# A change to a kernel

A Trainium2 kernel in Tile. Each change is traced through the code before it is run; then its result is given, and at the end why.

## The inputs

From the reference program:

~~~python
D_MODEL = 2048
BATCH = 1
SEQ = 256
DEPTH = 2
GRID_W = 64
MIX_WIDTH = D_MODEL
HALF = MIX_WIDTH // 2
HEAD_DIM = 128
NA_HEADS = HALF // HEAD_DIM
NA_WIN_ROWS_MAX = 8
NA_WIN_COLS = 16
HG_HEADS = HALF // HEAD_DIM
HG_EXPAND = 128
HG_FDIM = HG_HEADS * HG_EXPAND
HG_VDIM = HALF // HG_HEADS
HG_CHUNK = 64
POOL_WINDOWS = (2, 4, 8, 16)
POOL_GROUPS = len(POOL_WINDOWS)
POOL_GROUP_DIM = HALF // POOL_GROUPS
GQA_Q_HEADS = HALF // HEAD_DIM
GQA_KV_HEADS = 2
KV_W = GQA_KV_HEADS * HEAD_DIM
Q_BLOCK = 128
ROPE_THETA = 10000.0
FFN_HIDDEN = -(-8 * D_MODEL // (3 * 256)) * 256
AB_IN = 3 * HALF + 2 * HG_FDIM + HG_FDIM + 2 * HALF
CD_IN = HALF + HALF + 2 * KV_W
N_AB = (DEPTH + 1) // 2
N_CD = DEPTH // 2
DN_ALPHA = (2 * DEPTH) ** 0.25
DN_BETA = (8 * DEPTH) ** -0.25
LN_EPS = 1e-5
RMS_EPS = 1e-6
kernel_name = "hybrid_natten_hgrn2_pool_gqa_encoder"
_drawn_inputs = setup_inputs
def setup_inputs(seed: int = 0) -> dict:
    key = jax.random.key(seed)
    ks = jax.random.split(key, 19)
    n = jax.random.normal
    f32 = jnp.float32
    return {
        "x": n(ks[0], (BATCH, SEQ, D_MODEL), f32),
        "ab_w_in": n(ks[1], (N_AB, D_MODEL, AB_IN), f32) * D_MODEL ** -0.5,
        "ab_w_out": n(ks[2], (N_AB, MIX_WIDTH, D_MODEL), f32) * (MIX_WIDTH ** -0.5 * DN_BETA),
        "na_rpb": 0.1 * n(ks[3], (N_AB, NA_HEADS, 2 * NA_WIN_ROWS_MAX - 1, 2 * NA_WIN_COLS - 1), f32),
        "hg_lb_logits": 0.5 * n(ks[4], (N_AB, HG_FDIM), f32),
        "hg_norm_w": 1.0 + 0.1 * n(ks[5], (N_AB, HALF), f32),
        "cd_w_in": n(ks[6], (N_CD, D_MODEL, CD_IN), f32) * D_MODEL ** -0.5,
        "cd_w_out": n(ks[7], (N_CD, MIX_WIDTH, D_MODEL), f32) * (MIX_WIDTH ** -0.5 * DN_BETA),
        "pool_w": n(ks[8], (N_CD, POOL_GROUPS, POOL_GROUP_DIM, POOL_GROUP_DIM), f32) * POOL_GROUP_DIM ** -0.5,
        "pool_scale": 1.0 + 0.1 * n(ks[9], (N_CD, HALF), f32),
        "d_q_norm": 1.0 + 0.1 * n(ks[10], (N_CD, HEAD_DIM), f32),
        "d_k_norm": 1.0 + 0.1 * n(ks[11], (N_CD, HEAD_DIM), f32),
        "ln_mix_g": 1.0 + 0.1 * n(ks[12], (DEPTH, D_MODEL), f32),
        "ln_mix_b": 0.02 * n(ks[13], (DEPTH, D_MODEL), f32),
        "ffn_w_gate": n(ks[14], (DEPTH, D_MODEL, FFN_HIDDEN), f32) * D_MODEL ** -0.5,
        "ffn_w_up": n(ks[15], (DEPTH, D_MODEL, FFN_HIDDEN), f32) * D_MODEL ** -0.5,
        "ffn_w_down": n(ks[16], (DEPTH, FFN_HIDDEN, D_MODEL), f32) * (FFN_HIDDEN ** -0.5 * DN_BETA),
        "ln_ffn_g": 1.0 + 0.1 * n(ks[17], (DEPTH, D_MODEL), f32),
        "ln_ffn_b": 0.02 * n(ks[18], (DEPTH, D_MODEL), f32),
    }
def setup_inputs(seed=0):
    import zlib
    import numpy as np
    out = dict(_drawn_inputs(seed))
    spreads = {}
    factors = {'na_rpb': 8.0, 'hg_norm_w': 3.546, 'd_q_norm': 8.0, 'd_k_norm': 8.0, 'pool_scale': 2.727}
    for name, (base, spread) in spreads.items():
        noise = np.random.default_rng([zlib.crc32(name.encode()), seed]).standard_normal(out[name].shape)
        drawn = base * np.exp(spread * noise) if base else spread * noise
        out[name] = __import__('jax').numpy.asarray(drawn.astype(out[name].dtype))
    for name, factor in factors.items():
        out[name] = (out[name] * factor).astype(out[name].dtype)
    return out
~~~

## The kernel

This version passes the check below. Parts that the changes do not touch are left out, as marked.

~~~python
import math
from contextlib import ExitStack
import numpy as np
import concourse.bass as bass
import concourse.tile as tile
from concourse import mybir
from concourse._compat import with_exitstack
from concourse.masks import make_identity
F32 = mybir.dt.float32
F32R = mybir.dt.float32r
I32 = mybir.dt.int32
AF = mybir.ActivationFunctionType
ALU = mybir.AluOpType
PSUM = bass.MemoryType.PSUM
P = 128
T = 256
NT = T // P
D = 2048
KT = D // P
NCH = 512
HEADS = 8
HID = 5632
NHC = HID // NCH
GRID_W = 64
NA_COLS = 16
POOL_WINDOWS = (2, 4, 8, 16)
EDGE = max(POOL_WINDOWS) // 2
LEVELS = (1, 2, 4, 8, 16, 32, 64)
ALPHA = 4.0 ** 0.25
LN_EPS = 1e-5
RMS_EPS = 1e-6
QSCALE = 128 ** -0.5
FILL = -3.0e38
A_Q, A_K, A_V, H_Q, H_FF, H_FB, H_I, H_G = (8 * i for i in range(8))
def ab_plan():
    def chunk(kind, i):
        if kind in ("g", "v"):
            return [(H_G if kind == "g" else A_V) + 4 * i + a for a in range(4)]
        first, second = {"hgz": (H_FF, H_FB), "hgq": (H_Q, H_I), "qk": (A_Q, A_K)}[kind]
        return [first + 2 * i, first + 2 * i + 1, second + 2 * i, second + 2 * i + 1]
    return [((kind, i), chunk(kind, i)) for kind, i in AB_ORDER]
def cd_plan():
    return [
        ("kv", list(range(16, 20))),
        (("q", 0), list(range(8, 12))),
        (("c", 0), list(range(0, 4))),
        (("q", 1), list(range(12, 16))),
        (("c", 1), list(range(4, 8))),
    ]
AB_ORDER = (('hgz', 0), ('hgq', 0), ('hgz', 1), ('hgq', 1), ('g', 0), ('v', 0), ('qk', 0), ('qk', 1), ('hgz', 2), ('hgq', 2), ('hgz', 3), ('hgq', 3), ('v', 1), ('qk', 2), ('qk', 3), ('g', 1))
AB_OUT_GROUPS = (2, 0, 1, 3)
CD_OUT_GROUPS = (2, 0, 1, 3)
FIRST_STEP = 5
HELD = 6
FREE = 7
PHASES = ((0, 1, 2), (3, 4, 5, 6), (7, 8, 9, 10))
@with_exitstack
def trunk(ctx: ExitStack, tc: tile.TileContext, a, out):
    nc = tc.nc
    mult, add, sub = ALU.mult, ALU.add, ALU.subtract
    cp = ctx.enter_context(tc.tile_pool(name="cp", bufs=1))
    wp = ctx.enter_context(tc.tile_pool(name="wp", bufs=1))
    ap_ = ctx.enter_context(tc.tile_pool(name="acts", bufs=1))
    sm = ctx.enter_context(tc.tile_pool(name="sm", bufs=4))
    ps = ctx.enter_context(tc.tile_pool(name="ps", bufs=1, space=PSUM))
    mhalf = cp.tile([P, 32], F32, name="mhalf")[:, :8]
    nc.gpsimd.memset(mhalf, -0.5)
    ident = cp.tile([P, P], F32, name="ident")
    make_identity(nc, ident)
    def acc():
        return ps.tile([P, NCH], F32, tag="acc", name="acc", bufs=3)
    def trp():
        return ps.tile([P, NCH], F32, tag="tr", name="tr", bufs=2)
    def mxp():
        return ps.tile([P, NCH], F32, tag="mx", name="mx", bufs=3)
    def transpose(o, src, eye):
        return nc.tensor.transpose(o, src, eye)
    def split(hi, lo, src):
        nc.scalar.copy(hi, src)
        nc.vector.tensor_tensor(lo, src, hi.bitcast(F32), op=sub)
    pending = []
    rings = [(wp, 6)]
    turn = [0]
    def open_ring(pool, bufs):
        rings.append((pool, bufs))
        turn[0] = -12
    ahead = []
    held = [0]
    last_load = [None]
    first = [True]
    def load_half(src, between=()):
        behind = ahead if held[0] > 0 else ()
        held[0] -= 1
        slots = [r for r in rings for _ in range(r[1])]
        pool, bufs = rings[0] if turn[0] < 0 else slots[turn[0] * 3 % len(slots) if len(slots) % 3 else turn[0] % len(slots)]
        turn[0] += 1
        with tc.high_priority(offset=400):
            raw = wp.tile([P, 2, NCH], F32, tag="raw", name="raw", bufs=4)
            hi = pool.tile([P, 2, NCH], F32R, tag="whi", name="whi", bufs=bufs)
            lo = pool.tile([P, 2, NCH], F32R, tag="wlo", name="wlo", bufs=bufs)
            parts = 1 + len(between)
            n = 2 // parts
            for i in range(parts):
                if i:
                    between[i - 1]()
                s = slice(i * n, (i + 1) * n)
                load = nc.sync.dma_start(raw[:, s, :], src[:, s, :])
                if first[0]:
                    tc.keep_in_program_order(load)
                last_load[0] = load.ins
                with ExitStack() as order:
                    for ins in behind:
                        order.enter_context(tc.issue_after(ins))
                    split(hi[:, s, :], lo[:, s, :], raw[:, s, :])
        return hi, lo
    def mm_chunk(halves, lhs, outs, tok_major=False, after=None, before=None):
        n = len(halves)
        loaded = []
        def step():
            if next(pending[0], None) is None:
                pending.pop()
        def mms(i, tok, pin=False):
            hi, lo = loaded[i]
            k0 = halves[i][1]
            for kk in range(2):
                xh, xl = lhs(tok, k0 + kk)
                first = i == 0 and kk == 0
                last = i == n - 1 and kk == 1
                mm3(outs[tok], (xh, xl), (hi[:, kk, :], lo[:, kk, :]), first, last, pin)
        if tok_major:
            for i, (src, _) in enumerate(halves):
                if pending and i >= FREE:
                    held[0] = 1
                loaded.append(load_half(src))
            for tok in range(NT):
                for i in range(n):
                    if pending and i >= FIRST_STEP:
                        step()
                    mms(i, tok, True)
                    if pending and tok == 0:
                        held[0] = HELD
                while pending:
                    step()
                if after:
                    after(tok)
        else:
            for i, (src, _) in enumerate(halves):
                loaded.append(load_half(src, before(i) if before else ()))
                for tok in range(NT):
                    mms(i, tok)
            if after:
                for tok in range(NT):
                    after(tok)
    def rstd_of(var, n, scale=None, eps=LN_EPS):
        r = sm.tile([P, 8], F32, tag="rstd", name="rstd", bufs=6)
        if scale is None:
            nc.vector.tensor_scalar(r[:, :n], var, eps, None, op0=add)
        else:
            nc.vector.tensor_scalar(r[:, :n], var, scale, eps, op0=mult, op1=add)
        nc.gpsimd.tensor_tensor(r[:, :n], r[:, :n], mhalf[:, :n], op=ALU.pow)
        return r
    def new_xT():
        xh = [ap_.tile([P, KT, P], F32R, tag=f"xTh{t}", name=f"xTh{t}") for t in range(NT)]
        xl = [ap_.tile([P, KT, P], F32R, tag=f"xTl{t}", name=f"xTl{t}") for t in range(NT)]
        return xh, xl
    def new_yT():
        yh = ap_.tile([P, 4, T], F32R, tag="yTh", name="yTh", bufs=4)
        yl = ap_.tile([P, 4, T], F32R, tag="yTl", name="yTl", bufs=4)
        return yh, yl
    def x_lhs(xT):
        return lambda tok, k: (xT[0][tok][:, k, :], xT[1][tok][:, k, :])
    def y_lhs(groups):
        def f(tok, k):
            g = groups[k // 4]
            s = slice(tok * P, (tok + 1) * P)
            return g[0][:, k % 4, s], g[1][:, k % 4, s]
        return f
    def transpose4(src, hi, lo):
        t = trp()
        for k in range(4):
            transpose(t[:, k * P : (k + 1) * P], src[:, k * P : (k + 1) * P], ident)
        v = t.rearrange("p (k t) -> p k t", k=4)
        split(hi, lo, v)
    def split_tile(pool, shape, src, tag, bufs=1):
        hi = pool.tile(shape, F32R, tag=tag + "h", name=tag + "h", bufs=bufs)
        lo = pool.tile(shape, F32R, tag=tag + "l", name=tag + "l", bufs=bufs)
        if src is not None:
            split(hi, lo, src)
        return hi, lo
    def mm3(o, lhs, rhs, start, stop, pin=False):
        for n, (a, b) in enumerate(((1, 0), (0, 0), (0, 1))):
            ins = nc.tensor.matmul(o, lhs[a], rhs[b], start=start and n == 0, stop=stop and n == 2)
            if pin:
                tc.keep_in_program_order(ins)
    def at(pair, *ix):
        return pair[0][ix], pair[1][ix]
    def residual_tools(res, gam, bet, betT):
        stats = [sm.tile([P, 4, 6], F32, tag=f"st{t}", name=f"st{t}", bufs=1) for t in range(NT)]
        def evac(tok, n, psum, start, last):
            r = res[tok][:, n * NCH : (n + 1) * NCH]
            if start:
                nc.vector.scalar_tensor_tensor(r, r, ALPHA, psum, op0=mult, op1=add)
            else:
                nc.vector.tensor_tensor(r, r, psum, op=add)
            if last:
                nc.vector.bn_stats(stats[tok][:, n, :], r)
        def norm(tok, xT=None, out_rows=None):
            mv = sm.tile([P, 2], F32, tag="mv", name="mv", bufs=2)
            nc.vector.bn_aggr(mv, stats[tok])
            rstd = rstd_of(mv[:, 1:2], 1)
            def cols(j):
                s = slice(j * NCH, (j + 1) * NCH)
                return res[tok][:, s], gam[:, s], bet[:, s]
            def centre(j):
                r, g, _ = cols(j)
                return nc.vector.scalar_tensor_tensor(r, r, mv[:, 0:1], g, op0=sub, op1=mult)
            def scale(j):
                r, _, b = cols(j)
                return nc.vector.scalar_tensor_tensor(r, r, rstd[:, 0:1], b, op0=mult, op1=add)
            def store(j):
                nc.sync.dma_start(out_rows[tok * P : (tok + 1) * P, j * NCH : (j + 1) * NCH], cols(j)[0])
            if out_rows is None:
                for j in range(4):
                    dve = centre(j)
                for j in range(4):
                    r = cols(j)[0]
                    act = nc.scalar.activation(r, r, AF.Copy, scale=rstd[:, 0:1])
                ahead[:] = [dve.ins, act.ins]
                pending.append(flip(tok, xT))
            else:
                for j in (3, 0, 1):
                    tc.keep_in_program_order(centre(j))
                r, _, b = cols(3)
                nc.scalar.activation(r, r, AF.Copy, scale=rstd[:, 0:1])
                nc.gpsimd.tensor_tensor(r, r, b, op=add)
                for j in (0, 1, 2):
                    if j == 2:
                        tc.keep_in_program_order(centre(j))
                    tc.keep_in_program_order(scale(j))
                    store(j)
                store(3)
        def flip(tok, xT):
            for j in range(4):
                s = slice(j * NCH, (j + 1) * NCH)
                r = res[tok][:, s]
                with tc.high_priority(offset=1000):
# ... lines 247 to 249 left out
                    for part in range(2):
                        for k in range(4):
                            hi, lo = xT[0][tok][:, 4 * j + k, :], xT[1][tok][:, 4 * j + k, :]
                            tk, bk = t[:, k * P : (k + 1) * P], betT[:, 4 * j + k : 4 * j + k + 1]
                            if part == 0:
                                nc.scalar.activation(hi, tk, AF.Identity, bias=bk)
                            else:
                                nc.vector.scalar_tensor_tensor(lo, tk, bk, hi.bitcast(F32), op0=add, op1=sub)
                nc.gpsimd.tensor_tensor(r, r, bet[:, s], op=add)
                yield j
        return evac, norm
    def load_gb(pool, i, which):
        g = pool.tile([P, D], F32, tag="gam", name="gam", bufs=1)
        b = pool.tile([P, D], F32, tag="bet", name="bet", bufs=1)
        nc.sync.dma_start(g, a[f"ln_{which}_g"][i : i + 1, :].to_broadcast([P, D]))
        nc.sync.dma_start(b, a[f"ln_{which}_b"][i : i + 1, :].to_broadcast([P, D]))
        bT = pool.tile([P, 64], F32, tag="betT", name="betT", bufs=1)[:, :KT]
        nc.sync.dma_start(bT, a[f"ln_{which}_bT"][i])
        return g, b, bT
    def out_proj(w, order, groups, res, gb):
        evac, norm = residual_tools(res, *gb)
        lhs = y_lhs(groups)
        xT = new_xT()
        for n in range(4):
            outs = [acc() for _ in range(NT)]
            halves = [(w[n, 2 * g + i], 4 * g + 2 * i) for g in order for i in range(2)]
            def after(tok):
                with tc.high_priority(offset=1000 if n == 3 else 0):
                    evac(tok, n, outs[tok], True, True)
                    if n == 3:
                        norm(tok, xT)
            mm_chunk(halves, lhs, outs, tok_major=(n == 3), after=after)
        return xT
    def ffn(fp, layer, xT, res, gb, last):
        evac, norm = residual_tools(res, *gb)
        lhs = x_lhs(xT)
        new = None if last else new_xT
        nxt = [None]
        for pi, chunks in enumerate(PHASES):
            groups = {}
            for c in chunks:
                first = pi == 0 and c == 0
                gouts = [acc() for _ in range(NT)]
                sil = {}
                def silu(tok):
                    sil[tok] = fp.tile([P, NCH], F32, tag="sil", name="sil", bufs=3)
                    nc.scalar.activation(sil[tok], gouts[tok], AF.Silu)
                mm_chunk([(a[f"gate{layer}"][c, i], 2 * i) for i in range(8)], lhs, gouts, tok_major=first, after=silu)
                uouts = [acc() for _ in range(NT)]
                groups[c] = new_yT()
                def gated(tok):
                    nc.vector.tensor_tensor(sil[tok], sil[tok], uouts[tok], op=mult)
                    s = slice(tok * P, (tok + 1) * P)
                    transpose4(sil[tok], groups[c][0][:, :, s], groups[c][1][:, :, s])
                mm_chunk([(a[f"up{layer}"][c, i], 2 * i) for i in range(8)], lhs, uouts, after=gated)
            end = pi == len(PHASES) - 1
            if end and not last:
                nxt[0] = new_xT()
            gl = [groups[c] for c in chunks]
            for n in range(4):
                outs = [acc() for _ in range(NT)]
                halves = [(a[f"down{layer}"][n, 2 * c + i], 4 * ci + 2 * i) for ci, c in enumerate(chunks) for i in range(2)]
                def after(tok):
                    with tc.high_priority(offset=1000 if end and n == 3 else 0):
                        evac(tok, n, outs[tok], pi == 0, end)
                        if end and n == 3:
                            norm(tok, nxt[0], out if last else None)
                mm_chunk(halves, y_lhs(gl), outs, tok_major=(end and n == 3), after=after)
        return nxt[0]
    def attend(pool, probs, v_of):
        pts = []
        for p in probs:
            t = trp().rearrange("p (k q) -> p k q", k=NT)
            for kt in range(NT):
                for qt in range(NT):
                    transpose(t[:, kt, qt * P : (qt + 1) * P], p[:, qt, kt * P : (kt + 1) * P], ident)
            pts.append(split_tile(pool, [P, NT, T], t, "pt", 2))
        o = mxp().rearrange("p (h q) -> p h q", h=2)
        for h, pt in enumerate(pts):
            for kt in range(NT):
                mm3(o[:, h, :], v_of(h, kt), at(pt, slice(None), kt), kt == 0, kt == NT - 1)
        return o
    def exp_rows(pool, src, nm):
        e = pool.tile([P, NT, T], F32, tag="e", name="e", bufs=2)
        z = sm.tile([P, NT], F32, tag="z", name="z")
        for qt in range(NT):
            nc.scalar.activation(e[:, qt, :], src[:, qt, :], AF.Exp, bias=nm[:, qt : qt + 1], accum_out=z[:, qt : qt + 1])
        rz = sm.tile([P, NT], F32, tag="rz", name="rz")
        nc.vector.reciprocal(rz, z)
        for qt in range(NT):
            nc.vector.tensor_scalar(e[:, qt, :], e[:, qt, :], rz[:, qt : qt + 1], None, op0=mult)
        return e
    def ab_mixer(mp, xT, yT):
        def load_x(i):
            if i % 2:
                return ()
            x0 = mp.tile([P, NT, 4, P], F32, tag=("nat", "nat", "att", "obn")[i // 2], name="x0", bufs=2 - i // 4)
            s = slice(2 * i, 2 * i + 4)
            def part(tok):
                with tc.high_priority(offset=400):
                    tc.keep_in_program_order(nc.sync.dma_start(x0[:, tok], a["xT"][tok, :, s, :]))
                    split(xT[0][tok][:, s, :], xT[1][tok][:, s, :], x0[:, tok])
# ... lines 352 to 356 left out
        masks = mp.tile([P, len(LEVELS) + 1, P], I32, name="masks", bufs=1)
        colmask = mp.tile([P, GRID_W], F32, name="colmask", bufs=1)
        normw = mp.tile([P, HEADS * P], F32, name="normw", bufs=1)
        lg, ex, rs, lbp, lb, om = (sm.tile([P, HEADS], F32, name=n, bufs=1) for n in ("lg", "ex", "rs", "lbp", "lb", "om"))
        def constants_in():
            first[0] = False
            with tc.issue_after(last_load[0]):
                nc.sync.dma_start(lg, a["lb_logits"])
                nc.sync.dma_start(masks, a["level_masks"])
                nc.sync.dma_start(normw, a["hg_norm_w"][0:1, :].to_broadcast([P, HEADS * P]))
                nc.sync.dma_start(colmask, a["col_mask"])
            nc.vector.tensor_tensor(ex, lg, lg, op=sub)
            nc.scalar.activation(ex, ex, AF.Exp)
            nc.vector.reciprocal(rs, ex)
            nc.vector.tensor_tensor(lbp, ex, rs, op=mult)
            nc.vector.tensor_tensor(lb, lbp, lbp, op=sub)
            nc.vector.tensor_scalar(om, lb, -1.0, 1.0, op0=mult, op1=add)
        lhs = x_lhs(xT)
        obn, hg, vn = {}, {}, {}
        def pair(tag, bufs=2):
            return mp.tile([P, 2, T], F32, tag=tag, name=tag, bufs=bufs)
        def nat(outs, scale=None):
            t = mp.tile([P, NT, NCH], F32, tag="nat", name="nat", bufs=2)
            for tok in range(NT):
                if scale is None:
                    nc.scalar.copy(t[:, tok, :], outs[tok])
                else:
                    nc.scalar.activation(t[:, tok, :256], outs[tok][:, :256], AF.Copy, scale=scale)
                    nc.scalar.copy(t[:, tok, 256:], outs[tok][:, 256:])
            return t
        def pairT(t, col):
            q = trp().rearrange("p (h t) -> p h t", h=2)
            for h in range(2):
                for tok in range(NT):
                    transpose(
                        q[:, h, tok * P : (tok + 1) * P], t[:, tok, col + h * P : col + (h + 1) * P], ident
                    )
            return q
# ... lines 395 to 409 left out
        def hgq(i, outs):
            st = hg.pop(i)
            Pf, Pb, kf, kb = st["Pf"], st["Pb"], st["kf"], st["kb"]
            t = mp.tile([P, NT, 256], F32, tag="nat", name="natq", bufs=2)
            v = mp.tile([P, NT, 256], F32, tag="hv", name="hv", bufs=1)
# ... lines 415 to 425 left out
            att = mp.tile([P, 2, 4, P], F32, tag="att", name="att", bufs=1)
            def scores(kk, qq, cross):
                m = mxp().rearrange("p (g t) -> p g t", g=4)
                for h in range(2):
# ... lines 430 to 439 left out
            def mask(l):
                return masks[:, l : l + 1, :].to_broadcast([P, 4, P])
            for l, m in enumerate(LEVELS + (P,)):
                def cut(x, which):
                    return x.rearrange("p h (b w m) -> p (h b) w m", w=2, m=m)[:, :, which, :]
# ... lines 445 to 458 left out
                    def total(x, which, e):
                        return cut(x, which)[:, :, e : e + 1].to_broadcast([P, g, m])
# ... lines 461 to 478 left out
            ss = sm.tile([P, 4], F32, tag="ss", name="ss")
            j = mp.tile([P, P], F32, tag="junk", name="junk", bufs=1)
# ... lines 481 to 485 left out
            if i % 2 == 0:
                obn[i // 2] = mp.tile([P, NT, NCH], F32, tag="obn", name="obn", bufs=1)
# ... lines 488 to 501 left out
        def gate(j, outs):
            for tok in range(NT):
                sg = mp.tile([P, NCH], F32, tag="gsg", name="gsg", bufs=1)
                nc.scalar.activation(sg, outs[tok], AF.Sigmoid)
                nc.vector.tensor_tensor(sg, sg, outs[tok], op=mult)
                nc.vector.tensor_tensor(sg, sg, obn[j][:, tok, :], op=mult)
                s = slice(tok * P, (tok + 1) * P)
                transpose4(sg, yT[2 + j][0][:, :, s], yT[2 + j][1][:, :, s])
        def vals(j, outs):
            vn[j] = split_tile(mp, [P, NT, NCH], None, "av")
            for tok in range(NT):
                split(vn[j][0][:, tok, :], vn[j][1][:, tok, :], outs[tok])
        def natten(i, outs):
# ... lines 515 to 518 left out
            for h in range(2):
                bias = mp.tile([P, NT, T], F32, tag="bias", name="bias", bufs=2)
# ... lines 521 to 529 left out
            for h in range(2):
                bias = biases[h]
                s_ps = mxp().rearrange("p (q k) -> p q k", q=NT)
                for qt in range(NT):
                    q = at(qT, slice(None), h, slice(qt * P, (qt + 1) * P))
                    mm3(s_ps[:, qt, :], q, at(kT, slice(None), h), True, True)
                mx = sm.tile([P, NT], F32, tag="mx", name="mx")
                for qt in range(NT):
                    nc.vector.tensor_tensor_reduce(
# ... lines 539 to 542 left out
                        scalar=FILL,
                        op0=add,
                        op1=ALU.max,
                        accum_out=mx[:, qt : qt + 1],
                    )
                nm = sm.tile([P, NT], F32, tag="nm", name="nm")
                nc.vector.tensor_scalar(nm, mx, -1.0, None, op0=mult)
                probs.append(exp_rows(mp, bias, nm))
            col = [((2 * i + h) % 4) * P for h in range(2)]
            o = attend(mp, probs, lambda h, kt: at(vn[i // 2], slice(None), kt, slice(col[h], col[h] + P)))
            g, k0 = i // 2, 2 * (i % 2)
            split(yT[g][0][:, k0 : k0 + 2, :], yT[g][1][:, k0 : k0 + 2, :], o)
        do = {"hgz": hgz, "hgq": hgq, "g": gate, "v": vals, "qk": natten}
        for c, ((kind, i), _) in enumerate(ab_plan()):
            outs = [acc() for _ in range(NT)]
            mm_chunk([(a["ab_in"][c, n], 2 * n) for n in range(8)], lhs, outs, before=load_x if c == 0 else None)
            if c == 0:
                constants_in()
            do[kind](i, outs)
    def cd_mixer(mp, xT, yT):
        cc = mp.tile([P, NT, P], F32, name="cc", bufs=1)
        sn = mp.tile([P, NT, P], F32, name="sn", bufs=1)
        nc.sync.dma_start(cc, a["rope_cos"])
        nc.sync.dma_start(sn, a["rope_sin"])
        nw = {}
        for n in ("q", "k"):
            nw[n] = mp.tile([P, P], F32, name=f"nw{n}", bufs=1)
            nc.sync.dma_start(nw[n], a[f"d_{n}_norm"][0:1, :].to_broadcast([P, P]))
        nc.vector.tensor_scalar(nw["q"], nw["q"], QSCALE, None, op0=mult)
        pscale = mp.tile([P, 64], F32, name="pscale", bufs=1)[:, :8]
        nc.sync.dma_start(pscale, a["pool_scale"])
        rcount = mp.tile([P, 4, 2, EDGE], F32, name="rcount", bufs=1)
        nc.sync.dma_start(rcount, a["rcount"])
        band = mp.tile([P, 4, NT, T], F32R, name="band", bufs=1)
        for g in range(0, 4, 2):
            s = slice(g, g + 2)
            raw = wp.tile([P, 2, NT, T], F32, tag="raw", name="braw", bufs=4)
            nc.sync.dma_start(raw, a["band"][:, s])
            nc.scalar.copy(band[:, s], raw)
        lhs = x_lhs(xT)
        st = {}
        def normed(src, nh, w, tok):
            ss = sm.tile([P, 4], F32, tag="ss", name="ss")
            j = mp.tile([P, P], F32, tag="junk", name="junk", bufs=1)
# ... lines 587 to 589 left out
            x = mp.tile([P, 4, P], F32, tag="rx", name="rx", bufs=2)
            for h in range(nh):
                nc.vector.scalar_tensor_tensor(x[:, h, :], src[:, h, :], rstd[:, h : h + 1], w, op0=mult, op1=mult)
            y = mp.tile([P, 4, P], F32, tag="ry", name="ry", bufs=1)
# ... lines 594 to 606 left out
        def kv(outs):
            v = split_tile(mp, [P, NT, 256], None, "dv")
            t = trp().rearrange("p (h t) -> p h t", h=2)
            for tok in range(NT):
                split(v[0][:, tok, :], v[1][:, tok, :], outs[tok][:, 256:])
                x = normed(outs[tok][:, :256].rearrange("p (h d) -> p h d", d=P), 2, nw["k"], tok)
                for h in range(2):
                    transpose(t[:, h, tok * P : (tok + 1) * P], x[:, h, :], ident)
            st["v"], st["kT"] = v, split_tile(mp, [P, 2, T], t, "dkT")
        def q(j, outs):
# ... lines 617 to 624 left out
            for hp in range(2):
                probs = []
                for h in range(2):
# ... lines 628 to 631 left out
                    nm = sm.tile([P, NT], F32, tag="nm", name="nm")
# ... lines 633 to 636 left out
        def pool(j, outs):
            c = split_tile(mp, [P, NT, NCH], None, "cn")
            for tok in range(NT):
                split(c[0][:, tok, :], c[1][:, tok, :], outs[tok])
            for gg in range(2):
                g = 2 * j + gg
                pw = mp.tile([P, 2, T], F32, tag="pw", name="pw", bufs=2)
                nc.sync.dma_start(pw, a["pool_w"][:, g])
                pt_ps = mxp().rearrange("p (c t) -> p c t", c=2)
                for ct in range(2):
                    col = gg * 256 + ct * P
                    for tt in range(NT):
                        for e in (1, 0):
                            nc.tensor.matmul(
                                pt_ps[:, ct, :],
                                c[e][:, tt, col : col + P],
                                band[:, g, tt, :],
                                start=(tt == 0 and e == 1),
                                stop=(tt == NT - 1 and e == 0),
                            )
                pt = mp.tile([P, 2, T], F32, tag="ppt", name="ppt", bufs=1)
                nc.vector.tensor_copy(pt, pt_ps)
                for e, s in ((0, slice(0, EDGE)), (1, slice(T - EDGE, T))):
                    nc.vector.tensor_tensor(
                        pt[:, :, s], pt[:, :, s], rcount[:, g : g + 1, e, :].to_broadcast([P, 2, EDGE]), op=mult
                    )
                y_ps = mxp().rearrange("p (c t) -> p c t", c=2)
                for dt in range(2):
                    for ct in range(2):
                        w = pw[:, ct, dt * P : (dt + 1) * P]
                        nc.tensor.matmul(y_ps[:, dt, :], w, pt[:, ct, :], start=(ct == 0), stop=(ct == 1))
                for dt in range(2):
                    k = 2 * gg + dt
                    sc = pscale[:, 2 * g + dt : 2 * g + dt + 1]
                    hi, lo = yT[j][0][:, k, :], yT[j][1][:, k, :]
                    nc.scalar.activation(hi, y_ps[:, dt, :], AF.Identity, scale=sc)
                    nc.vector.scalar_tensor_tensor(lo, y_ps[:, dt, :], sc, hi.bitcast(F32), op0=mult, op1=sub)
        for c, (kind, _) in enumerate(cd_plan()):
            outs = [acc() for _ in range(NT)]
            mm_chunk([(a["cd_in"][c, n], 2 * n) for n in range(8)], lhs, outs, tok_major=(c == 0))
            if kind == "kv":
                kv(outs)
            elif kind[0] == "q":
                q(kind[1], outs)
            else:
                pool(kind[1], outs)
    xT = new_xT()
    yT = [new_yT() for _ in range(4)]
    with tc.tile_pool(name="ab", bufs=1) as mp:
        ab_mixer(mp, xT, yT)
    rp = ctx.enter_context(tc.tile_pool(name="res", bufs=1))
    res = [rp.tile([P, D], F32, name=f"res{t}") for t in range(NT)]
    for tok in range(NT):
        nc.sync.dma_start(res[tok], a["x"][tok * P : (tok + 1) * P, :])
    open_ring(ctx.enter_context(tc.tile_pool(name="wx", bufs=1)), 2)
    with tc.tile_pool(name="f0", bufs=1) as fp:
        open_ring(fp, 3)
        xT = out_proj(a["ab_out"], AB_OUT_GROUPS, yT, res, load_gb(fp, 0, "mix"))
        xT = ffn(fp, 0, xT, res, load_gb(fp, 0, "ffn"), False)
    rings.pop()
    yT = [new_yT() for _ in range(4)]
    with tc.tile_pool(name="cd", bufs=1) as mp:
        cd_mixer(mp, xT, yT)
    with tc.tile_pool(name="f1", bufs=1) as fp:
        open_ring(fp, 3)
        xT = out_proj(a["cd_out"], CD_OUT_GROUPS, yT, res, load_gb(fp, 1, "mix"))
        ffn(fp, 1, xT, res, load_gb(fp, 1, "ffn"), True)
def constants():
    i = np.arange(P)
    x = i[:, None] ^ i[None, :]
    masks = np.stack([(x >= m) & (x < 2 * m) for m in LEVELS] + [x == 0], axis=1).astype(np.int32)
    col = np.arange(GRID_W)
    start = np.clip(col - NA_COLS // 2, 0, GRID_W - NA_COLS)
    inside = (col[None, :] >= start[:, None]) & (col[None, :] < start[:, None] + NA_COLS)
    colmask = np.tile(np.where(inside, 0.0, FILL), (2, 1)).astype(np.float32)
    pos = np.arange(T)
    band = np.zeros((4, T, T), np.float32)
    rcount = np.ones((4, T), np.float32)
    for g, w in enumerate(POOL_WINDOWS):
        lo, hi = np.clip(pos - w // 2, 0, T), np.clip(pos + w // 2, 0, T)
        for t in range(T):
            n = hi[t] - lo[t]
            band[g, lo[t] : hi[t], t] = 1.0 if n < w else 1.0 / w
            band[g, t, t] -= n if n < w else 1.0
            if n < w:
                rcount[g, t] = np.float32(1.0) / np.float32(n)
    rcount = np.stack([rcount[:, :EDGE], rcount[:, -EDGE:]], axis=1)
    band = band.reshape(4, NT, P, T).transpose(2, 0, 1, 3)
    nf = P // 4
    inv = (np.float32(10000.0) ** (-np.arange(nf, dtype=np.float32) / np.float32(nf))).astype(np.float32)
    row, c = (pos // GRID_W).astype(np.float32), (pos % GRID_W).astype(np.float32)
    ang = np.concatenate([row[:, None] * inv, c[:, None] * inv], axis=-1)
    cos, sin = np.cos(ang), np.sin(ang)
    cc = np.repeat(cos, 2, axis=-1)
    sn = np.stack([-sin, sin], axis=-1).reshape(T, P)
    lay = lambda t: t.reshape(NT, P, P).transpose(1, 0, 2)
    return {
        "level_masks": masks,
        "col_mask": colmask,
        "band": band,
        "rcount": np.tile(rcount, (P, 1, 1, 1)),
        "rope_cos": lay(cc),
        "rope_sin": lay(sn),
    }
def pieces(w, blocks=None):
    k, n = w.shape
    if blocks is None:
        v = w.reshape(k // 256, 2, P, n // NCH, NCH).transpose(3, 0, 2, 1, 4)
    else:
        v = w.reshape(k // 256, 2, P, n // P, P)[:, :, :, blocks, :]
        v = v.reshape(k // 256, 2, P, n // NCH, NCH).transpose(3, 0, 2, 1, 4)
    return np.ascontiguousarray(v)
def layout(i):
    f = {k: np.asarray(v) for k, v in i.items()}
    x = f["x"][0]
    col = np.arange(GRID_W)
    shift = np.clip(col[None, :] - col[:, None] + NA_COLS - 1, 0, 2 * NA_COLS - 2)
    rel = f["na_rpb"][0][:, 4:11]
    m = {
        "x": x,
        "xT": x.T.reshape(KT, P, NT, P).transpose(2, 1, 0, 3),
        "ab_in": pieces(f["ab_w_in"][0], [b for _, bl in ab_plan() for b in bl]),
        "ab_out": pieces(f["ab_w_out"][0]),
        "na_bias": rel[:, :, shift].transpose(0, 2, 1, 3),
        "lb_logits": f["hg_lb_logits"].reshape(HEADS, P).T,
        "hg_norm_w": f["hg_norm_w"],
        "cd_in": pieces(f["cd_w_in"][0], [b for _, bl in cd_plan() for b in bl]),
        "cd_out": pieces(f["cd_w_out"][0]),
        "pool_w": f["pool_w"][0].reshape(4, 2, P, 256).transpose(2, 0, 1, 3),
        "pool_scale": f["pool_scale"].reshape(8, P).T,
        "d_q_norm": f["d_q_norm"],
        "d_k_norm": f["d_k_norm"],
        "ln_mix_g": f["ln_mix_g"],
        "ln_mix_b": f["ln_mix_b"],
        "ln_ffn_g": f["ln_ffn_g"],
        "ln_ffn_b": f["ln_ffn_b"],
        "ln_mix_bT": f["ln_mix_b"].reshape(2, KT, P).transpose(0, 2, 1),
        "ln_ffn_bT": f["ln_ffn_b"].reshape(2, KT, P).transpose(0, 2, 1),
    }
    for l in range(2):
        m[f"gate{l}"] = pieces(f["ffn_w_gate"][l])
        m[f"up{l}"] = pieces(f["ffn_w_up"][l])
        m[f"down{l}"] = pieces(f["ffn_w_down"][l])
    m.update(constants())
    return {f"in_{k}": np.ascontiguousarray(v) for k, v in m.items()}
def build(nc, arrays):
    args = {}
    for name, v in arrays.items():
        t = nc.dram_tensor(name, v.shape, mybir.dt.from_np(v.dtype), kind="ExternalInput")
        args[name[3:]] = t.ap()
    out = nc.dram_tensor("out", (T, D), F32, kind="ExternalOutput").ap()
    with tile.TileContext(nc, schedule_with_timeline_sim=True) as tc:
        trunk(tc, args, out)
def kernel(**inputs):
    import concourse.bacc as bacc
    from concourse.bass_utils import run_bass_kernel_spmd
    arrays = layout(inputs)
    nc = bacc.Bacc("TRN2", target_bir_lowering=False, num_devices=1, dynamic_dma_scratch_size=1024)
    build(nc, arrays)
    r = run_bass_kernel_spmd(nc, [arrays], core_ids=[0])
    return r.results[0]["out"].reshape(1, T, D)
~~~

## The check

Each version is built for the chip and then run in the instruction-level simulator with its race detector on. The run must end, and the outputs must be finite and agree with the reference within bounds. A version can fail by a data race, a semaphore race, a deadlock, NaN or inf, wrong values, a read of memory that it has not written, or a refusal by the build. The simulator fills memory that was never written with NaN and refuses most reads of bytes that still belong to an earlier tile. Tile gives a tile its slot at its first write; tiles of one tag take their slots in the order in which the code first writes them, while other ready work may be reordered; a deadlock over slots is found when the kernel is built. The race detector takes semaphore waits and drains, with what follows from them, as order. Queue order serves between TensorE's matmuls and transposes, except in the row-tile case below; on another engine it does not order a compute instruction's write after an earlier compute instruction's read, whatever the distance. It also counts as data races, when nothing orders them, two engines on one PSUM bank and 32-partition quadrant, reads included; two matmuls from different row tiles of one tiling mode into one bank and quadrant; and two Pool instructions in which different Q7 cores both read or both write the same 16 partitions, the cores being counted from each operand's start partition. A wait on an engine's compute instruction covers its earlier compute instructions. Most reads of SBUF or PSUM bytes last written under another tensor's name are refused, padding included.

## Change 1, to the kernel above

~~~diff
--- before.py
+++ after.py
@@ -54,6 +54,8 @@
 HELD = 6
 FREE = 7
 PHASES = ((0, 1, 2), (3, 4, 5, 6), (7, 8, 9, 10))
+PAIRS = (0, 1, 5, 2, 3, 6, 4, 7)
+SEVEN = (5, 6, 7)
 @with_exitstack
 def trunk(ctx: ExitStack, tc: tile.TileContext, a, out):
     nc = tc.nc
@@ -62,24 +64,35 @@
     wp = ctx.enter_context(tc.tile_pool(name="wp", bufs=1))
     ap_ = ctx.enter_context(tc.tile_pool(name="acts", bufs=1))
     sm = ctx.enter_context(tc.tile_pool(name="sm", bufs=4))
-    ps = ctx.enter_context(tc.tile_pool(name="ps", bufs=1, space=PSUM))
+    banks = {}
+    def open_banks(kind):
+        if banks:
+            banks["stack"].close()
+        stack = ctx.enter_context(ExitStack())
+        pool = stack.enter_context(tc.tile_pool(name="ps", bufs=1, space=PSUM, reuse_waits="tile"))
+        banks.update(stack=stack, pool=pool, kind=kind, side=0)
+    def bank(tag, bufs):
+        return banks["pool"].tile([P, NCH], F32, tag=tag, name=tag, bufs=bufs)
+    def side_bank(other=False):
+        return bank("ab"[banks["side"] ^ other] + "side", 4)
+    open_banks("uses")
     mhalf = cp.tile([P, 32], F32, name="mhalf")[:, :8]
     nc.gpsimd.memset(mhalf, -0.5)
     ident = cp.tile([P, P], F32, name="ident")
     make_identity(nc, ident)
     def acc():
-        return ps.tile([P, NCH], F32, tag="acc", name="acc", bufs=3)
+        return bank("acc", 3) if banks["kind"] == "uses" else side_bank()
     def trp():
-        return ps.tile([P, NCH], F32, tag="tr", name="tr", bufs=2)
+        return bank("tr", 2) if banks["kind"] == "uses" else side_bank(True)
     def mxp():
-        return ps.tile([P, NCH], F32, tag="mx", name="mx", bufs=3)
+        return bank("mx", 3)
     def transpose(o, src, eye):
         return nc.tensor.transpose(o, src, eye)
     def split(hi, lo, src):
         nc.scalar.copy(hi, src)
         nc.vector.tensor_tensor(lo, src, hi.bitcast(F32), op=sub)
     pending = []
-    rings = [(wp, 6)]
+    rings = [(wp, 4)]
     turn = [0]
     def open_ring(pool, bufs):
         rings.append((pool, bufs))
@@ -113,6 +126,8 @@
                         order.enter_context(tc.issue_after(ins))
                     split(hi[:, s, :], lo[:, s, :], raw[:, s, :])
         return hi, lo
+    def two(k):
+        return k, k + 1
     def mm_chunk(halves, lhs, outs, tok_major=False, after=None, before=None):
         n = len(halves)
         loaded = []
@@ -121,9 +136,8 @@
                 pending.pop()
         def mms(i, tok, pin=False):
             hi, lo = loaded[i]
-            k0 = halves[i][1]
             for kk in range(2):
-                xh, xl = lhs(tok, k0 + kk)
+                xh, xl = lhs(tok, halves[i][1][kk])
                 first = i == 0 and kk == 0
                 last = i == n - 1 and kk == 1
                 mm3(outs[tok], (xh, xl), (hi[:, kk, :], lo[:, kk, :]), first, last, pin)
@@ -272,7 +286,7 @@
         xT = new_xT()
         for n in range(4):
             outs = [acc() for _ in range(NT)]
-            halves = [(w[n, 2 * g + i], 4 * g + 2 * i) for g in order for i in range(2)]
+            halves = [(w[n, 2 * g + i], two(4 * g + 2 * i)) for g in order for i in range(2)]
             def after(tok):
                 with tc.high_priority(offset=1000 if n == 3 else 0):
                     evac(tok, n, outs[tok], True, True)
@@ -280,42 +294,139 @@
                         norm(tok, xT)
             mm_chunk(halves, lhs, outs, tok_major=(n == 3), after=after)
         return xT
-    def ffn(fp, layer, xT, res, gb, last):
-        evac, norm = residual_tools(res, *gb)
+    def forms_of(sp, xT):
+        n = len(SEVEN)
+        k = [slice(2 * SEVEN[0] + e, 2 * SEVEN[0] + 2 * n, 2) for e in range(2)]
+        xs = sp.tile([P, NT, 2 * n, P], F32, tag="rs", name="xs", bufs=1)
+        for t in range(NT):
+            s = slice(2 * SEVEN[0], 2 * SEVEN[0] + 2 * n)
+            nc.vector.tensor_tensor(xs[:, t], xT[0][t][:, s, :].bitcast(F32), xT[1][t][:, s, :].bitcast(F32), op=add)
+        x11, x12, x21, x22 = (xs[:, t, e : 2 * n : 2, :] for t in range(2) for e in range(2))
+        fs = sp.tile([P, 4, n, P], F32, tag="z", name="fs", bufs=1)
+        e, f, g, h = (fs[:, i] for i in range(4))
+        nc.vector.tensor_tensor(e, x22, x21, op=sub)
+        nc.vector.tensor_tensor(f, e, x11, op=add)
+        nc.vector.tensor_tensor(g, x11, x21, op=sub)
+        nc.vector.tensor_tensor(h, x12, f, op=sub)
+        hi, lo = split_tile(sp, [P, 4, n, P], fs, "fm")
+        out = []
+        for i in range(n):
+            k1, k2 = 2 * SEVEN[i], 2 * SEVEN[i] + 1
+            x = lambda t, k: (xT[0][t][:, k, :], xT[1][t][:, k, :])
+            e, f, g, h = (at((hi, lo), slice(None), j, i) for j in range(4))
+            out.append({"11": x(0, k1), "12": x(0, k2), "22": x(1, k2), "e": e, "f": f, "g": g, "h": h})
+        return dict(zip(SEVEN, out))
+    def load_seven(sp, src):
+        with tc.high_priority(offset=400):
+            raw = sp.tile([P, 4, NCH], F32, tag="rs", name="rs", bufs=1)
+            hi = sp.tile([P, 7, NCH], F32R, tag="sh", name="sh", bufs=2)
+            lo = sp.tile([P, 7, NCH], F32R, tag="sl", name="sl", bufs=2)
+            z = sp.tile([P, 4, NCH], F32, tag="z", name="z", bufs=1)
+            last_load[0] = nc.sync.dma_start(raw, src).ins
+            nc.scalar.copy(hi[:, :3], raw[:, :3])
+            nc.vector.tensor_tensor(z[:, :2], raw[:, 0:3:2], raw[:, 3:4].to_broadcast([P, 2, NCH]), op=add)
+            nc.vector.tensor_tensor(z[:, 2], z[:, 0], raw[:, 2], op=add)
+            nc.vector.tensor_tensor(z[:, 3], z[:, 2], raw[:, 1], op=add)
+            nc.vector.tensor_tensor(lo[:, :3], raw[:, :3], hi[:, :3].bitcast(F32), op=sub)
+            split(hi[:, 3:], lo[:, 3:], z)
+        return lambda i: (hi[:, i, :], lo[:, i, :])
+    SEVEN_ORDER = ((0, "11", "p1"), (5, "f", "p6"), (3, "e", "p5"), (4, "g", "p7"), (1, "12", "c11"), (2, "h", "c12"), (6, "22", "c21"))
+    def unit(sp, w, lhs, forms, yT):
+        b = {n: side_bank() for n in ("c11", "c21", "c12", "c22")}
+        begun = set()
+        def product(name, x, wt, last):
+            mm3(b[name], x, wt, name not in begun, last)
+            begun.add(name)
+        sevens = [p for p in PAIRS if p in SEVEN]
+        plain = [p for p in PAIRS if p not in SEVEN]
+        for p in PAIRS:
+            if p in SEVEN:
+                if p == sevens[0]:
+                    b.update((n, side_bank(True)) for n in ("p1", "p6", "p5", "p7"))
+                wt = load_seven(sp, w[p])
+                for i, x, name in SEVEN_ORDER:
+                    product(name, forms[p][x], wt(i), p == sevens[-1])
+            else:
+                for n, ks in ((0, (2 * p, 2 * p + 1)), (1, (2 * p + 1, 2 * p))):
+                    hi, lo = load_half(w[p][:, 2 * n : 2 * n + 2])
+                    for tok in range(NT):
+                        for kk in range(2):
+                            name = f"c{tok + 1}{n + 1}"
+                            product(name, lhs(tok, ks[kk]), (hi[:, kk, :], lo[:, kk, :]), name == "c22" and p == plain[-1] and kk == 1)
+        with tc.high_priority(offset=1000):
+            g0, w_, v, x = (sp.tile([P, NCH], F32, tag=n, name=n, bufs=1) for n in ("g0", "g1", "u0", "u1"))
+            nc.scalar.copy(g0, b["p1"])
+            nc.vector.tensor_tensor(w_, g0, b["p6"], op=sub)
+            nc.vector.tensor_tensor(v, w_, b["p5"], op=add)
+            nc.vector.tensor_tensor(w_, w_, b["p7"], op=add)
+            nc.vector.tensor_tensor(x, w_, b["p5"], op=add)
+            nc.vector.tensor_tensor(g0, g0, b["c11"], op=add)
+            nc.scalar.activation(g0, g0, AF.Silu)
+            nc.vector.tensor_tensor(v, b["c12"], v, op=sub)
+            nc.vector.tensor_tensor(w_, w_, b["c21"], op=add)
+            nc.scalar.activation(w_, w_, AF.Silu)
+            nc.vector.tensor_tensor(x, b["c22"], x, op=sub)
+            banks["side"] ^= 1
+            for tok, (g, u) in enumerate(((g0, v), (w_, x))):
+                nc.vector.tensor_tensor(g, g, u, op=mult)
+                s = slice(tok * P, (tok + 1) * P)
+                transpose4(g, yT[0][:, :, s], yT[1][:, :, s])
+    def ffn(layer, xT, res, mix_pool, close_mix, last):
         lhs = x_lhs(xT)
-        new = None if last else new_xT
-        nxt = [None]
+        w = a[f"gu{layer}"]
+        def whole(c, pool, first):
+            gouts = [acc() for _ in range(NT)]
+            sil = {}
+            def silu(tok):
+                sil[tok] = pool.tile([P, NCH], F32, tag="sil", name="sil", bufs=3)
+                nc.scalar.activation(sil[tok], gouts[tok], AF.Silu)
+            mm_chunk([(w[c, i][:, :2], (2 * i, 2 * i + 1)) for i in range(8)], lhs, gouts, tok_major=first, after=silu)
+            uouts = [acc() for _ in range(NT)]
+            y = new_yT()
+            def gated(tok):
+                nc.vector.tensor_tensor(sil[tok], sil[tok], uouts[tok], op=mult)
+                s = slice(tok * P, (tok + 1) * P)
+                transpose4(sil[tok], y[0][:, :, s], y[1][:, :, s])
+            mm_chunk([(w[c, i][:, 2:], (2 * i + 1, 2 * i)) for i in range(8)], lhs, uouts, after=gated)
+            return y
+        groups = {0: whole(0, mix_pool, True)}
+        close_mix()
+        stack = ExitStack()
+        sp = stack.enter_context(tc.tile_pool(name=f"s{layer}", bufs=1))
+        open_banks("sides")
+        forms = forms_of(sp, xT)
+        nxt = None
         for pi, chunks in enumerate(PHASES):
-            groups = {}
+            end = pi == len(PHASES) - 1
             for c in chunks:
-                first = pi == 0 and c == 0
-                gouts = [acc() for _ in range(NT)]
-                sil = {}
-                def silu(tok):
-                    sil[tok] = fp.tile([P, NCH], F32, tag="sil", name="sil", bufs=3)
-                    nc.scalar.activation(sil[tok], gouts[tok], AF.Silu)
-                mm_chunk([(a[f"gate{layer}"][c, i], 2 * i) for i in range(8)], lhs, gouts, tok_major=first, after=silu)
-                uouts = [acc() for _ in range(NT)]
-                groups[c] = new_yT()
-                def gated(tok):
-                    nc.vector.tensor_tensor(sil[tok], sil[tok], uouts[tok], op=mult)
-                    s = slice(tok * P, (tok + 1) * P)
-                    transpose4(sil[tok], groups[c][0][:, :, s], groups[c][1][:, :, s])
-                mm_chunk([(a[f"up{layer}"][c, i], 2 * i) for i in range(8)], lhs, uouts, after=gated)
-            end = pi == len(PHASES) - 1
-            if end and not last:
-                nxt[0] = new_xT()
+                if c not in groups:
+                    groups[c] = new_yT()
+                    unit(sp, w[c], lhs, forms, groups[c])
             gl = [groups[c] for c in chunks]
+            if end:
+                stack.close()
+                open_banks("uses")
+                fp = stack.enter_context(tc.tile_pool(name=f"e{layer}", bufs=1))
+                open_ring(fp, 7)
+                gb = load_gb(fp, layer, "ffn")
+                nxt = None if last else new_xT()
+                evac, norm = residual_tools(res, *gb)
+            else:
+                evac, _ = residual_tools(res, None, None, None)
             for n in range(4):
                 outs = [acc() for _ in range(NT)]
-                halves = [(a[f"down{layer}"][n, 2 * c + i], 4 * ci + 2 * i) for ci, c in enumerate(chunks) for i in range(2)]
+                halves = [(a[f"down{layer}"][n, 2 * c + i], two(4 * ci + 2 * i)) for ci, c in enumerate(chunks) for i in range(2)]
                 def after(tok):
                     with tc.high_priority(offset=1000 if end and n == 3 else 0):
                         evac(tok, n, outs[tok], pi == 0, end)
                         if end and n == 3:
-                            norm(tok, nxt[0], out if last else None)
+                            norm(tok, nxt, out if last else None)
                 mm_chunk(halves, y_lhs(gl), outs, tok_major=(end and n == 3), after=after)
-        return nxt[0]
+            if not end:
+                banks["side"] ^= 1
+        rings.pop()
+        stack.close()
+        return nxt
     def attend(pool, probs, v_of):
         pts = []
         for p in probs:
@@ -555,7 +666,7 @@
         do = {"hgz": hgz, "hgq": hgq, "g": gate, "v": vals, "qk": natten}
         for c, ((kind, i), _) in enumerate(ab_plan()):
             outs = [acc() for _ in range(NT)]
-            mm_chunk([(a["ab_in"][c, n], 2 * n) for n in range(8)], lhs, outs, before=load_x if c == 0 else None)
+            mm_chunk([(a["ab_in"][c, n], two(2 * n)) for n in range(8)], lhs, outs, before=load_x if c == 0 else None)
             if c == 0:
                 constants_in()
             do[kind](i, outs)
@@ -673,7 +784,7 @@
                     nc.vector.scalar_tensor_tensor(lo, y_ps[:, dt, :], sc, hi.bitcast(F32), op0=mult, op1=sub)
         for c, (kind, _) in enumerate(cd_plan()):
             outs = [acc() for _ in range(NT)]
-            mm_chunk([(a["cd_in"][c, n], 2 * n) for n in range(8)], lhs, outs, tok_major=(c == 0))
+            mm_chunk([(a["cd_in"][c, n], two(2 * n)) for n in range(8)], lhs, outs, tok_major=(c == 0))
             if kind == "kv":
                 kv(outs)
             elif kind[0] == "q":
@@ -682,25 +793,32 @@
                 pool(kind[1], outs)
     xT = new_xT()
     yT = [new_yT() for _ in range(4)]
-    with tc.tile_pool(name="ab", bufs=1) as mp:
-        ab_mixer(mp, xT, yT)
+    with tc.tile_pool(name="wab", bufs=1) as wab:
+        rings.append((wab, 2))
+        with tc.tile_pool(name="ab", bufs=1) as mp:
+            ab_mixer(mp, xT, yT)
+    rings.pop()
     rp = ctx.enter_context(tc.tile_pool(name="res", bufs=1))
     res = [rp.tile([P, D], F32, name=f"res{t}") for t in range(NT)]
     for tok in range(NT):
         nc.sync.dma_start(res[tok], a["x"][tok * P : (tok + 1) * P, :])
-    open_ring(ctx.enter_context(tc.tile_pool(name="wx", bufs=1)), 2)
-    with tc.tile_pool(name="f0", bufs=1) as fp:
-        open_ring(fp, 3)
-        xT = out_proj(a["ab_out"], AB_OUT_GROUPS, yT, res, load_gb(fp, 0, "mix"))
-        xT = ffn(fp, 0, xT, res, load_gb(fp, 0, "ffn"), False)
+    def layer_end(i, w, groups, yT, last):
+        stack = ExitStack()
+        fp = stack.enter_context(tc.tile_pool(name=f"f{i}", bufs=1))
+        open_ring(fp, 7)
+        def close():
+            rings.pop()
+            stack.close()
+        xT = out_proj(w, groups, yT, res, load_gb(fp, i, "mix"))
+        return ffn(i, xT, res, fp, close, last)
+    xT = layer_end(0, a["ab_out"], AB_OUT_GROUPS, yT, False)
+    yT = [new_yT() for _ in range(4)]
+    with tc.tile_pool(name="wcd", bufs=1) as wcd:
+        open_ring(wcd, 4)
+        with tc.tile_pool(name="cd", bufs=1) as mp:
+            cd_mixer(mp, xT, yT)
     rings.pop()
-    yT = [new_yT() for _ in range(4)]
-    with tc.tile_pool(name="cd", bufs=1) as mp:
-        cd_mixer(mp, xT, yT)
-    with tc.tile_pool(name="f1", bufs=1) as fp:
-        open_ring(fp, 3)
-        xT = out_proj(a["cd_out"], CD_OUT_GROUPS, yT, res, load_gb(fp, 1, "mix"))
-        ffn(fp, 1, xT, res, load_gb(fp, 1, "ffn"), True)
+    layer_end(1, a["cd_out"], CD_OUT_GROUPS, yT, True)
 def constants():
     i = np.arange(P)
     x = i[:, None] ^ i[None, :]
@@ -746,6 +864,9 @@
         v = w.reshape(k // 256, 2, P, n // P, P)[:, :, :, blocks, :]
         v = v.reshape(k // 256, 2, P, n // NCH, NCH).transpose(3, 0, 2, 1, 4)
     return np.ascontiguousarray(v)
+def pairs(gate, up):
+    g, u = (w.reshape(KT // 2, 2, P, w.shape[1] // NCH, NCH).transpose(3, 0, 2, 1, 4) for w in (gate, up))
+    return np.ascontiguousarray(np.concatenate([g, u[:, :, :, ::-1]], axis=3))
 def layout(i):
     f = {k: np.asarray(v) for k, v in i.items()}
     x = f["x"][0]
@@ -774,8 +895,7 @@
         "ln_ffn_bT": f["ln_ffn_b"].reshape(2, KT, P).transpose(0, 2, 1),
     }
     for l in range(2):
-        m[f"gate{l}"] = pieces(f["ffn_w_gate"][l])
-        m[f"up{l}"] = pieces(f["ffn_w_up"][l])
+        m[f"gu{l}"] = pairs(f["ffn_w_gate"][l], f["ffn_w_up"][l])
         m[f"down{l}"] = pieces(f["ffn_w_down"][l])
     m.update(constants())
     return {f"in_{k}": np.ascontiguousarray(v) for k, v in m.items()}
~~~

### Trace

1. The diff in order.
   - `PAIRS` and `SEVEN` are added.
   - The fixed PSUM pool becomes `open_banks`. Kind "uses" has acc 3, tr 2 and mx 3; kind "sides" has aside 4 and bside 4.
   - `rings` starts as `[(wp, 4)]` instead of 6.
   - `two` and explicit k pairs replace `k0`.
   - `forms_of`, `load_seven` and `unit` are new, in pool `s{layer}` (tags rs, z, fmh, fml, sh, sl, g0, g1, u0, u1).
   - `ffn` is rewritten, with pool `e{layer}` for its end.
   - The mixers get ring pools `wab` (2) and `wcd` (4), and `wx` is gone. `layer_end` opens a ring of 7.
   - The host function `pairs` packs gate and up into `gu{l}`.

2. Banks. "uses" takes 3+2+3 = 8 banks and "sides" takes 4+4 = 8, so both fit. In `unit` with side 0, c11, c21, c12 and c22 take aside. At p=5 the four p banks take bside. After the reads, `banks["side"] ^= 1` makes `trp()` return `side_bank(True)`, which is aside again. The two transposes therefore follow the reads of the c banks whose slots they take. The next unit's c banks take bside, whose four p tiles are all read by the combine. Its p banks come on aside, after the two transposes. First writes follow code order, and no slot waits on a later tile. Each tile is a whole 2 KiB bank, so no `start` clears a neighbour's bits.

3. Is the seven-product algebra right? The host order is raw = g1, g2, u2, u1. `z` then holds g1+u1, u2+u1, g1+u1+u2, and that plus g2, at weight indices 3 to 6. The forms are e = x22-x21, f = e+x11, g = x11-x21 and h = x12-f.
   - C11 = p1 + x12·g2, as wanted.
   - C12 = h·u2 - p1 + p6 - p5 = x12·u2 + (f-e)(g1+u1) - x11·g1 = x12·u2 + x11·u1.
   - C21 = x22·S + p1 - p6 + p7 = x22·g2 + x21·g1.
   - C22 correction: -p1 + p6 - p7 - p5 = x22·u2 + x21·u1.

   All four agree. The plain pairs use `ks` (2p, 2p+1) for gate and (2p+1, 2p) for up, matching the reversed u.

4. Start and stop flags. `begun` is empty at p=0, so each c bank starts once, and each p bank starts at p=5. Stops come at p=7 for the names in `SEVEN_ORDER`. c22 stops at p=4, n=1, tok=1, kk=1, its last product.

5. Operands of the combine. Each VectorE instruction reads at most one PSUM tensor: `g0` is copied out first, then `w_`, `v` and `x` are SBUF. The Trainium skill's PSUM page allows one tensor input from PSUM. The Pool engine receives none. In `forms_of`, `xs` is [128,2,6,128] under tag rs, and both token halves are written before `x11` to `x22` are read. `fs` rows are written before `split_tile`.

6. Space in the s pool, bytes per partition: sh and sl 2·2·14336 = 57344, rs and z 16384, fm 12288, and four 2048 tiles 8192; the sum is 94208. Always live: cp 640, wp 16384+32768 = 49152, acts 65536, res 16384, and printed sm tiles 1280 at 32-byte padding. That gives 132992 + 94208 = 227200. The limit is 229376, less 1024 if the scratch argument counts per partition. It fits by about 1 KiB; small sm tiles in omitted lines are not countable. The f pool at 57344+16384+256+6144 = 80128 is smaller.

7. Lifetime of `bet` and `betT`. The mix flips are drained in `whole(0, mix_pool, True)` by `while pending: step()`, before `close_mix()`. The layer 0 end flips run in `cd_mixer`, after the e0 pool closes, so they read tiles of a closed pool. The earlier code likewise left f0 before those reads; here `wcd` may also lie over them, so the ring in that chunk needs its own count.

8. Ring counts for token-major chunks. Such a chunk calls `load_half` for all 8 halves, then runs tok 0 over i=0..7 and only then tok 1, with `mms(i, tok, True)` pinned by `keep_in_program_order`. All 8 halves must therefore be resident at once. The selection is `rings[0] if turn[0] < 0`, else an entry of `slots`.
   - `out_proj` n=3: `open_ring` sets turn to -12, three chunks use 24 turns, and n=3 begins at turn 12. `slots` has 4+7 = 11 entries and turn·3 mod 11 is distinct over 8 turns. It fits.
   - `whole(0)`: turns 20 to 27 on the same 11 slots. It fits.
   - The end of the last phase, n=3: turn -12 + 24 = 12, again 11 slots. It fits.

9. The cd chunk, c=0, is also token-major: `tok_major=(c == 0)`. Just before it the new code runs `open_ring(wcd, 4)`, which executes `turn[0] = -12`. Nothing between that and the chunk calls `load_half`, since the band loads use `wp.tile` directly. Its 8 halves therefore see turns -12, -11, ..., -5, all negative. Every one takes `rings[0] = (wp, 4)`; `wcd` is never chosen. Previously no `open_ring` stood here: turn was far above zero and 6+2 = 8 slots gave each half its own.

10. Run by hand. Halves 0 to 3 take wp whi slots 0 to 3. Half 4 needs the slot of half 0, whose readers on PE are mms(0, tok 0) and mms(0, tok 1). PE runs mms(0..3, tok 0), then mms(4, tok 0), which reads half 4. That matmul waits for the split of half 4, the split waits for the slot, and the slot waits for mms(0, tok 1). This last one is pinned behind mms(4..7, tok 0). Could tok 1 run early? Its accumulation is independent, but the pin on every matmul of the chunk forbids moving it. Could another slot serve? Tag whi in `wp` has `bufs=4` and no other pool is consulted. The cycle stands.

11. The remaining places. `wab` is appended without `open_ring`, so turn starts at 0 over 4+2 = 6 slots, and those chunks are not token-major. `unit` takes `load_half` from wp alone and consumes each half at once. sh and sl with 2 buffers are consumed in order. Omitted lines of `cd_mixer`, `flip`, `natten`, `hgq` and others do not decide the cycle.

12. Weighing. The algebra, flags and banks close. Space is tight but fits on the printed tiles. The closed-pool reads of `bet` are less certain than step 10, where eight simultaneously needed halves have four slots under a pinned order on every schedule. The forecast is a slot deadlock found when the kernel is built, in the first chunk of `cd_mixer`.

Verdict before the run: it deadlocks (chance of passing: 8 in 100).

### Result

The version deadlocked.

~~~text
DeadlockException: Deadlock detected!
Tile whi_9895 (needed by I-9898, InstTensorCopy from kernel.py::92) is waiting for a slot of tag 'whi' (without tag= or offset=, a tile's tag is its name) of pool 'wp' (bufs=4); all of that tag's slots are held by whi_9871, whi_9877, whi_9883, whi_9889.
Tile raw_9906 (needed by I-9909, InstDMACopy from kernel.py::120) is waiting for a slot of tag 'raw' (without tag= or offset=, a tile's tag is its name) of pool 'wp' (bufs=4); all of that tag's slots are held by braw_9862, braw_9865, raw_9894, raw_9900.
If the tiles on a line above must be live at the same time, raise bufs= for their tag or give some of them another tag.
  line 915, in kernel: build(nc, arrays)
  line 908, in build: with tile.TileContext(nc, schedule_with_timeline_sim=True) as tc:
~~~

## Trying a fix

Steps 9 and 10 found it: `whi_9895` is half 4 of the first `cd_in` chunk, and `whi_9871` to `whi_9889` are halves 0 to 3 in `wp`. `wcd` must join without resetting `turn`; step 7's pending flips must finish before `wcd` covers `bet`.

~~~diff
--- before.py
+++ after.py
@@ -425,4 +425,7 @@
             if not end:
                 banks["side"] ^= 1
+        while pending:
+            if next(pending[0], None) is None:
+                pending.pop()
         rings.pop()
         stack.close()
@@ -815,5 +818,5 @@
     yT = [new_yT() for _ in range(4)]
     with tc.tile_pool(name="wcd", bufs=1) as wcd:
-        open_ring(wcd, 4)
+        rings.append((wcd, 4))
         with tc.tile_pool(name="cd", bufs=1) as mp:
             cd_mixer(mp, xT, yT)
~~~

The chunk starts at turn 20; `turn * 3 % 8` is distinct over eight turns, four halves per pool. The drain puts every layer 0 flip before the halves that may wait for `e0`'s bytes, so likely pins in the left-out `flip` lines cannot close a cycle. Ring space stays at eight slots, as in the passing kernel. A fault in values or in the combine's PSUM accesses may still have been hidden, which lowers the chance somewhat. Chance of passing: 77 in 100.

The patched version passed the check.

The run confirms that the two hunks together pass; it was not made on a chip. The `append` cures the slot fault. The drain moves the token 1 flip from between the matmuls of the first `cd_in` chunk, in the order of the code, to before that chunk. No run tested either hunk alone. "step 7's pending flips must finish before `wcd` covers `bet`" is unproven: only the token 1 flip was pending, and its pins were a guess at left-out lines.

## Why change 1 failed

A token-major chunk whose matmuls are kept in program order needs a slot for each half that it loads before its first matmul, in the pools that the ring index selects. The rule follows from `mm_chunk` and `load_half`. Before the change no `open_ring` stood between the layer 0 `ffn` and this chunk, and the turn was past zero over the six slots of `wp` and the two of `wx`.

On a chip. The build stops while the instructions are being ordered, so no program exists and nothing reaches a chip.

The trace in hindsight. The forecast was right. Step 9 decided it, and step 10 followed the cycle through.

Step 7 is false in "The mix flips are drained in `whole(0, mix_pool, True)`" and "The layer 0 end flips run in `cd_mixer`". `after(0)` queues the token 0 flip, and `while pending: step()` drains it in the token 1 pass of the same chunk. Only the token 1 flip is left for the following chunk.

The slot counts of step 8 and the byte sums of step 6 recount correctly, and the patched version built without a space refusal. Its pass does not settle the closed-pool doubt of step 7, because the drain places the last reads of `bet` and `betT` before the `e0` pool closes.

To carry over. When a change moves buffers between rotating pools or adds a call that resets the rotation, compute the slot of every tile that a token-major chunk holds at once. Spare buffers do not help if the reset index never selects them.
